# A change to a kernel

A Trainium2 kernel in raw Bass for eight cores. Each change is traced through the code before it is run; then its result is given, and at the end why.

## The inputs

From the reference program:

~~~python
D_MODEL = 1024
BATCH = 32
SEQ = 2048
DEPTH = 1
DEC_BATCH = 32
DEC_SEQ = 32
PAST_LEN = 4096
CHUNK = 64
D_MIX = D_MODEL
D_LRU = D_MIX // 2
D_CONV = D_MIX - D_LRU
LRU_HEADS = 8
LRU_HEAD_DIM = D_LRU // LRU_HEADS
LRU_CONV_W = 4
LRU_C = 8.0
CM_KERNEL = 31
D_FF = ((8 * D_MODEL // 3 + 127) // 128) * 128
N_MOD = 9
EPS = 1e-6
ADA_SCALE = 0.02
kernel_name = "hybrid_rglru_conformer_stream_step"
def setup_inputs(seed: int = 0) -> dict:
    key = jax.random.key(seed)
    ks = jax.random.split(key, 40)
    def nrm(k, shape, scale):
        return jax.random.normal(k, shape, jnp.float32) * scale
    def gain(k, shape):
        return 1.0 + 0.1 * jax.random.normal(k, shape, jnp.float32)
    u = jax.random.uniform(ks[21], (DEPTH, D_LRU), jnp.float32, minval=0.9, maxval=0.999)
    a_base = u ** (1.0 / LRU_C)
    lru_lambda = jnp.log(a_base) - jnp.log1p(-a_base)
    return {
        "x_prompt": nrm(ks[0], (BATCH, SEQ, D_MODEL), 1.0),
        "x_sample": nrm(ks[1], (DEC_BATCH, DEC_SEQ, D_MODEL), 1.0),
        "state_lru_h": nrm(ks[2], (DEPTH, DEC_BATCH, D_LRU), 0.5),
        "state_lru_conv": nrm(ks[3], (DEPTH, DEC_BATCH, LRU_CONV_W - 1, D_LRU), 1.0),
        "state_cm_conv": nrm(ks[4], (DEPTH, DEC_BATCH, CM_KERNEL - 1, D_CONV), 1.0),
        "c_prompt": nrm(ks[5], (BATCH, D_MODEL), 1.0),
        "c_sample": nrm(ks[6], (DEC_BATCH, D_MODEL), 1.0),
        "w_ada": nrm(ks[7], (DEPTH, D_MODEL, N_MOD * D_MODEL), ADA_SCALE),
        "b_ada": nrm(ks[8], (DEPTH, N_MOD * D_MODEL), 0.01),
        "ffn1_g": gain(ks[9], (DEPTH, D_MODEL)),
        "ffn1_wg": nrm(ks[10], (DEPTH, D_MODEL, D_FF), D_MODEL ** -0.5),
        "ffn1_wu": nrm(ks[11], (DEPTH, D_MODEL, D_FF), D_MODEL ** -0.5),
        "ffn1_wd": nrm(ks[12], (DEPTH, D_FF, D_MODEL), D_FF ** -0.5),
        "mix_g": gain(ks[13], (DEPTH, D_MODEL)),
        "w_in": nrm(ks[14], (DEPTH, D_MODEL, 2 * D_LRU + 2 * D_CONV), D_MODEL ** -0.5),
        "lru_conv_w": nrm(ks[15], (DEPTH, LRU_CONV_W, D_LRU), LRU_CONV_W ** -0.5),
        "lru_conv_b": nrm(ks[16], (DEPTH, D_LRU), 0.01),
        "lru_wa": nrm(ks[17], (DEPTH, LRU_HEADS, LRU_HEAD_DIM, LRU_HEAD_DIM), LRU_HEAD_DIM ** -0.5),
        "lru_ba": nrm(ks[18], (DEPTH, D_LRU), 0.01),
        "lru_wx": nrm(ks[19], (DEPTH, LRU_HEADS, LRU_HEAD_DIM, LRU_HEAD_DIM), LRU_HEAD_DIM ** -0.5),
        "lru_bx": nrm(ks[20], (DEPTH, D_LRU), 0.01),
        "lru_lambda": lru_lambda,
        "cm_dw_w": nrm(ks[22], (DEPTH, CM_KERNEL, D_CONV), CM_KERNEL ** -0.5),
        "cm_dw_b": nrm(ks[23], (DEPTH, D_CONV), 0.01),
        "cm_ln_g": gain(ks[24], (DEPTH, D_CONV)),
        "cm_ln_b": nrm(ks[25], (DEPTH, D_CONV), 0.01),
        "out_g_lru": gain(ks[26], (DEPTH, D_LRU)),
        "out_g_conv": gain(ks[27], (DEPTH, D_CONV)),
        "w_out": nrm(ks[28], (DEPTH, D_MIX, D_MODEL), D_MIX ** -0.5),
        "ffn2_g": gain(ks[29], (DEPTH, D_MODEL)),
        "ffn2_wg": nrm(ks[30], (DEPTH, D_MODEL, D_FF), D_MODEL ** -0.5),
        "ffn2_wu": nrm(ks[31], (DEPTH, D_MODEL, D_FF), D_MODEL ** -0.5),
        "ffn2_wd": nrm(ks[32], (DEPTH, D_FF, D_MODEL), D_FF ** -0.5),
        "final_g": gain(ks[33], (D_MODEL,)),
    }
~~~

## The kernel

This version passes the check below. Parts that the changes do not touch are left out, as marked.

~~~python
import contextlib
import numpy as np
import concourse.bass as bass
import concourse.mybir as mybir
from concourse.bass_utils import run_bass_kernel_spmd
F32 = mybir.dt.float32
BF16 = mybir.dt.bfloat16
AF = mybir.ActivationFunctionType
ALU = mybir.AluOpType
NCORES = 8
D = 1024
DFF = 2816
NJ = DFF // 128
DL = 512
SEQ = 2048
DSEQ = 32
NPT = 4 * SEQ
NST = 4 * DSEQ
NTOK = NPT + NST
NSEQ = 8
EPS = 1e-6
TINY = 1e-18
NT = 512
NTILE = 17
NRES = 14
NSLOT = 2 * NTILE - NRES
RING = 4
KINDS = [1, 0, 2, 4, 3, 5, 7, 6, 8]
SETS = dict(silu="silu_and_others", gelu="gelu_apprx_tanh_and_others", ln="natural_log_exp_and_others")
TAB = 9 * 8 + 3 * 8 + 8 + 4 * 44 + 4 * 16
def ntok(t):
    return NT if t < 15 else 384 if t == 15 else 256
def col0(t):
    return NT * t if t <= 15 else 8064
def segs(t):
    if t < 16:
        return [(min(t // 4, 3), 0, ntok(t), 0)]
    return [(3, 0, 128, 0)] + [(4 + i, 128 + 32 * i, 32, 1 + i) for i in range(4)]
def fresh(t):
    return t < 16 and t % 4 == 0
def ends(t):
    return t in (3, 7, 11, 16)
def cu_width(t):
    return 30 * len(segs(t)) + ntok(t)
def pass1(q):
    out = []
    for u in range(NJ):
        out.append(("gu", q, u))
        if q and u == 0:
            out.append(("xsplit", q - 1))
        if q and u == 1:
            out.append(("xstat", q - 1))
        if 3 <= u <= 17 and u % 2:
            out.append(("fs", q + 1, (u - 3) // 2))
        if 1 <= q <= 12 and u in (7, 13):
            out.append(("mods", 12 + 2 * (q - 1) + (u == 13)))
        if u == 19:
            out.append(("fsplit", q + 1))
        if u == 20:
            out.append(("fstat", q + 1))
    out += [("ln",), ("frs", q + 1)]
    if q == NRES - 1:
        out.append(("lrsf", 0))
    out += [("fh", q + 1, 0), ("fh", q + 1, 1)]
    for n in range(8):
        out.append(("dn", q, n))
        if n + 2 < 8:
            out.append(("fh", q + 1, n + 2))
    out.append(("silu",))
    return out
def slot(s):
    q = NRES + s
    tf = q + 1 if q + 1 < NTILE else None
    t = s if s < NTILE else None
    m0 = s - 1 if 0 <= s - 1 < NTILE else None
    m1 = s - 2 if 0 <= s - 2 < NTILE else None
    at = [[] for _ in range(NJ)]
    at[0].append(("xsplit", q - 1))
    at[1] += [("ln",), ("xstat", q - 1)]
    if m1 is not None:
        at[1].append(("l2", m1))
    at[1].append(("silu",))
    if q - 1 >= NTILE:
        at[2] += [("y", q - 1 - NTILE, k) for k in range(8)]
    if m1 is not None:
        at[3] += [("mtl", m1, c) for c in range(4)]
        at[4] += [("mtc", m1, c) for c in range(4)]
        for n in range(8):
            at[6 + n].append(("wo", m1, n))
            at[6 + n].append(("x2s", m1, n))
    if m0 is not None:
        for c in range(4):
            at[6 + 3 * c].insert(0, ("cn", m0, c))
            at[3 + 3 * c].append(("zc", m0, c))
            at[7 + 3 * c].append(("lnq", m0, c))
            at[13 + c].append(("yb", m0, c))
            at[14 + c].append(("g", m0, c))
    if tf is not None:
        for k in range(8):
            at[3 + 2 * k].append(("fs", tf, k))
        at[19].append(("fsplit", tf))
        at[20].append(("fstat", tf))
    if t is not None:
        for k in range(8):
            at[13 + k].append(("front", t, k))
    if m1 is not None:
        at[16].append(("x2split", m1))
        at[18].append(("x2stat", m1))
    if m0 is not None:
        at[18].append(("lns", m0))
        at[19].append(("lnv", m0))
    out = []
    for u in range(NJ):
        out.append(("gu", q, u))
# ... lines 115 to 120 left out
    if m1 is not None:
        out.append(("lx2", m1))
        h = [("h2", m1, k) for k in range(8)]
    if m0 is not None:
        out.append(("lln", m0))
    if s + 1 < NTILE:
        out.append(("lrsf", s + 1))
    M = m0 is not None
    beside = [[] for _ in range(9)]
    if M:
        beside[0] += [("asA", m0, 0), ("asA", m0, 1)]
    beside[0] += h[0:2]
    if M:
        beside[0] += [("asM", m0, 0)]
    beside[1] += h[2:4]
    if M:
        beside[1] += [("asB", m0, 0), ("asA", m0, 2), ("asM", m0, 1), ("asB", m0, 1), ("asA", m0, 3)]
    beside[2] += h[4:6]
    if M:
        beside[2] += [("b", m0, 0), ("asM", m0, 2), ("b", m0, 1), ("asB", m0, 2), ("asM", m0, 3), ("asB", m0, 3)]
    beside[3] += h[6:8]
    if M:
        beside[3] += [("lnm", m0, 0), ("lnm", m0, 1), ("b", m0, 2), ("scan", m0, 0), ("b", m0, 3), ("gelu",)]
        beside[4] += [("gel", m0, c) for c in range(4)]
        beside[4] += [("lo", m0, 0), ("scan", m0, 1), ("lnm", m0, 2), ("lnm", m0, 3), ("silu",)]
        beside[5] += [("csil", m0, 0), ("csil", m0, 1), ("csq", m0, 0), ("scan", m0, 2), ("lo", m0, 1)]
        beside[6] += [("csil", m0, 2), ("csq", m0, 1), ("lsq", m0, 0), ("scan", m0, 3), ("lo", m0, 2), ("csil", m0, 3)]
        beside[7] += [("csq", m0, 2), ("lsq", m0, 1), ("lo", m0, 3), ("csq", m0, 3), ("lsq", m0, 2)]
        beside[8] += [("lsq", m0, 3)]
    else:
        beside[3].append(("silu",))
    if t is not None:
        for c in range(4):
            beside[5 + c].insert(0, ("zl", t, c))
            beside[5 + c].append(("cv4", t, c))
    if M:
        beside[8].append(("lst", m0))
    for n in range(8):
        out += beside[n] + [("dn", q, n)]
    return out + beside[8]
ORDER = []
for _q in range(NRES):
    ORDER += pass1(_q)
for _s in range(NSLOT):
    ORDER += slot(_s)
ORDER += [("xsplit", 2 * NTILE - 1), ("ln",), ("xstat", 2 * NTILE - 1)]
ORDER += [("y", NTILE - 1, k) for k in range(8)]
BANK = {}
XW = {}
SQ = {}
AD = {}
HL = {}
_bn = [0] * 8
_hlb = []
def _bank(b, *key):
    BANK[key] = (b, _bn[b])
    _bn[b] += 1
def _square(key, k):
    SQ[key] = len(SQ)
    if k:
        AD[key] = len(AD)
XSTORE = {}
_xst = [0, 0, 0]
HEAD = [("mods", u) for u in range(8)] + [("fs", 0, k) for k in range(8)] + [("fsplit", 0), ("fstat", 0)]
HEAD += [("mods", u) for u in range(8, 12)]
for _st in HEAD + ORDER:
    _k, _a = _st[0], _st[1:]
    if _k == "mods":
        _bank(7, "mods", *_a)
    elif _k in ("zl", "zc"):
# ... lines 191 to 199 left out
    elif _k in ("fstat", "xstat", "x2stat"):
        _bank(4, _k, *_a)
    elif _k in ("lns", "lst"):
        _bank(6, _k, 0, *_a)
        _bank(7, _k, 1, *_a)
    if _k in ("fsplit", "xsplit", "x2split"):
# ... lines 206 to 210 left out
    if _k in ("wo", "front", "dn"):
        XW[_st] = len(XW)
    if _k == "dn" and _a[0] < NTILE:
        _i = XW[_st] % 3
        _xst[_i] += 1
        XSTORE[_a] = (_i, _xst[_i])
    if _k in ("fs", "dn", "x2s", "lnq", "csq", "lsq"):
        _square(_st, _a[1])
XWORDER = sorted(XW, key=XW.get)
HLORDER = sorted(HL, key=HL.get)
SPLITS = [k for k in HLORDER if k[0] not in ("lns", "lst")]
def hl_bank(key):
    if key[0] in ("lns", "lst"):
        return BANK[key[0], 1, key[1]]
    return BANK[key]
class Own:
    def __init__(self, eng, sem):
        self.eng, self.sem, self.n = eng, sem, 0
    def step(self, ins):
        ins.then_inc(self.sem, 1)
        self.n += 1
        return self.n
    def wait(self, v=None):
        self.eng.wait_ge(self.sem, self.n if v is None else v)
def build_program():
    nc = bass.Bass("TRN2", target_bir_lowering=False)
    es = contextlib.ExitStack()
    base = nc.sbuf_base + 31 & ~31
    def din(name, shape):
        return nc.dram_tensor(name, list(shape), F32, kind="ExternalInput").ap()
    def dout(name, shape):
        return nc.dram_tensor(name, list(shape), F32, kind="ExternalOutput").ap()
    def dint(name, shape, dt=F32):
        return nc.dram_tensor(name, list(shape), dt, kind="Internal").ap()
    def sem(name):
        return es.enter_context(nc.semaphore(name))
# ... lines 247 to 264 left out
    WB = [dint("wb%d" % i, [33, 128, 2112], BF16)[:, :, 0:2048] for i in (1, 2)]
# ... lines 266 to 269 left out
    PS = [es.enter_context(nc.psum_tensor("ps%d" % i, [128, 512], F32)) for i in range(8)]
    def sb(name, shape, dt, off):
        return nc.alloc_sbuf_tensor_at(name, list(shape), dt, offset=base + off)
    def size(shape, dt):
        return int(np.prod(shape[1:])) * (2 if dt == BF16 else 4)
    class Lay:
        def __init__(self, off):
            self.off = off
        def __call__(self, name, shape, dt):
            o = self.off
            self.off += (size(shape, dt) + 31) & ~31
            assert base + self.off <= nc.sbuf_usable_end, (name, self.off)
            return sb(name, shape, dt, o)
    OV = 90112 + 45056
# ... lines 284 to 286 left out
    L = Lay(0)
# ... lines 288 to 296 left out
    MT = sb("MT", [128, 8, NT], BF16, o)
    iy = L("iy", [128, 4, NT], F32)
    gl = L("gl", [128, 4, NT], F32)
    v = L("v", [128, 4, NT], F32)
    R = L("R", [128, 4, 540], BF16)
    LX = L("LX", [128, 516], F32)
    CU = L("CU", [128, 544], BF16)
    yb = L("yb", [128, NT], BF16)
    rsM = L("rsM", [128, NT], F32)
# ... lines 306 to 308 left out
    LCO = L("LCO", [128, 4, NSEQ, 3], F32)
    LHO = L("LHO", [128, 4, NSEQ], F32)
    assert L.off <= OV, L.off
    L = Lay(OV)
    hT = L("hT", [128, 8, NT], BF16)
    aT = L("aT", [128, NJ, NT], BF16)
    X = L("X", [128, 8, NT], F32)
    sg = [L("sg%d" % i, [128, NT], BF16) for i in range(2)]
    xw = [L("xw%d" % i, [128, NT], F32) for i in range(3)]
    S1 = L("S1", [128, NT], F32)
    o = L.off
    S2 = L("S2", [128, NT], F32)
# ... lines 321 to 324 left out
    rsB = L("rsB", [128, NT], F32)
    slab1 = sb("slab11", [128, 8, 256], BF16, o)
    rsA = L("rsA", [128, NT], F32)
# ... lines 328 to 331 left out
    MOD = L("MOD", [128, 9, 8, NSEQ], F32)
# ... lines 333 to 336 left out
    LXH = L("LXH", [128, 4, 15], F32)
    CUH = L("CUH", [128, 4, 150], BF16)
    zc = L("zc", [128, 32], F32)
    epsc = L("epsc", [128, 1], F32)
    onec = L("onec", [128, 1], F32)
    T = [tC, rsB]
# ... lines 343 to 347 left out
    def vs(c, i):
        return v5[:, c, i:i + 1]
# ... lines 350 to 369 left out
    s_g, s_u, s_sg, s_at, s_wd, s_dn, s_dne = [sem("s_" + n) for n in ("g", "u", "sg", "at", "wd", "dn", "dne")]
    s_sq, s_add, s_vs, s_hl = sem("s_sq"), sem("s_add"), sem("s_vs"), sem("s_hl")
    s_rsA, s_h, s_rsF, s_fr = sem("s_rsA"), sem("s_h"), sem("s_rsF"), sem("s_fr")
    s_rsC, s_tr, s_a, s_am, s_be, s_b, s_sc, s_hs = [sem("s_" + n) for n in ("rsC", "tr", "a", "am", "be", "b", "sc", "hs")]
    s_gl, s_lo, s_lm, s_ln, s_cs, s_cv, s_yb, s_ix = [sem("s_" + n) for n in ("gl", "lo", "lm", "ln", "cs", "cv", "yb", "ix")]
    s_mt, s_l2, s_fin, s_y, s_cmo = sem("s_mt"), sem("s_l2"), sem("s_fin"), sem("s_y"), sem("s_cmo")
    s_act, s_dve, s_pool = sem("s_act"), sem("s_dve"), sem("s_pool")
    def MODS(n):
        return 4 * n
    def hl_ready(e, key):
        if key[0] == "lns":
            e.wait_ge(s_vs, 3 * key[1] + 3)
            e.wait_ge(s_add, AD["lnq", key[1], 3] + 1)
        elif key[0] == "lst":
            e.wait_ge(s_add, AD["csq", key[1], 3] + 1)
            e.wait_ge(s_add, AD["lsq", key[1], 3] + 1)
        else:
            e.wait_ge(s_hl, 2 * SPLITS.index(key) + 2)
    def hl_free(e, key):
        if HL[key]:
            b, n = hl_bank(HLORDER[HL[key] - 1])
            e.wait_ge(s_full[b], n + 1)
    def xw_ready(e, st):
        e.wait_ge(d_xw[XW[st] % 3], 16 * (XW[st] // 3 + 1))
    def x1_stored(e, t, n):
        i, c = XSTORE[t, n]
        e.wait_ge(d_xst[i], 16 * c)
    block = es.enter_context(nc.Block())
    @block.tensor
    def _(e):
        def take(b, *key):
            n = BANK[key][1]
            if n:
                e.wait_ge(s_ev[b], n)
            return PS[b]
        def piece(q, p):
            P = 33 * (q - NRES) + p
            e.wait_ge(d_w[P % RING], 16 * (P // RING + 1))
            return ring[P % RING]
# ... lines 409 to 451 left out
        def mods(u):
            P = take(7, "mods", u)
# ... lines 454 to 467 left out
        def pair(key, t):
            nt = ntok(t)
            hl_ready(e, key)
            P = take(4, *key)
            e.matmul(P[:, 0:nt], lhsT=ones[:], rhs=hl[0][:, 0:nt], start=True, stop=False)
            e.matmul(P[:, 0:nt], lhsT=ones[:], rhs=hl[1][:, 0:nt], start=False, stop=True).then_inc(s_full[4], 1)
        def two(key):
            nt = ntok(key[1])
            hl_ready(e, key)
            for i in range(2):
                P = take(6 + i, key[0], i, key[1])
                e.matmul(P[:, 0:nt], lhsT=ones[:], rhs=hl[i][:, 0:nt], start=True, stop=True).then_inc(s_full[6 + i], 1)
        def zmm(b, name, i, t, c, col):
            nt = ntok(t)
            P = take(b, name, i, t, c)
            for k in range(8):
                ins = e.matmul(P[:, 0:nt], lhsT=Win[:, col, k, :], rhs=hTm[:, k, 0:nt], start=(k == 0), stop=(k == 7))
            ins.then_inc(s_full[b], 1)
        def cn(m, c):
            w = cu_width(m) - 30
            e.wait_ge(d_R[m % 2][c], 256 * (m // 2 + 1))
            P = take(6, "cn", m, c)
            for k in range(8):
                for g in range(4):
                    ins = e.matmul(P[32 * g:32 * g + 32, 0:w], lhsT=Wcv[:, 4 * c + g, k, :], rhs=R[:, g, 4 * k:4 * k + w],
                                   start=(k == 0), stop=(k == 7))
            ins.then_inc(s_full[6], 1)
        def wo(m, n):
            nt = ntok(m)
            if n == 0:
                e.wait_ge(s_mt, 8 * m + 8)
            P = take(4 + n % 2, "wo", m, n)
            for k in range(8):
                ins = e.matmul(P[:, 0:nt], lhsT=Wout[:, n, k, :], rhs=MT[:, k, 0:nt], start=(k == 0), stop=(k == 7))
            ins.then_inc(s_full[4 + n % 2], 1)
        e.wait_ge(s_cT, 1)
        e.wait_ge(s_con, 1)
        for st in HEAD + ORDER:
# ... lines 506 to 534 left out
            elif k == "g":
# ... lines 536 to 539 left out
                for i in range(2):
                    P = take(4 + i, "g", i, m, c)
# ... lines 542 to 544 left out
    def _(e):
        own = Own(e, s_act)
        def full(b, *key):
            e.wait_ge(s_full[b], BANK[key][1] + 1)
            return PS[b]
        def square(st, src, nt, S):
            if st[2] == 0:
                dst = S
            else:
                dst = sq[AD[st] % 2]
                if AD[st] >= 2:
                    e.wait_ge(s_add, AD[st] - 1)
            e.activation(out=dst[:, 0:nt], in_=src, func=AF.Square).then_inc(s_sq, 1)
        def split_done(key):
            e.wait_ge(s_hl, 2 * SPLITS.index(key) + 2)
        def root(dst, b, key, n, nt, done):
            P = full(b, *key)
            e.activation(out=dst[:, 0:nt], in_=P[:, 0:nt], func=AF.Ln, scale=1.0 / n, bias=epsc[:, 0:1]).then_inc(s_ev[b], 1)
            e.wait_ge(s_ev[b], BANK[key][1] + 1)
            e.activation(out=dst[:, 0:nt], in_=dst[:, 0:nt], func=AF.Exp, scale=-0.5).then_inc(done, 1)
# ... lines 565 to 570 left out
        own.step(e.activation(out=der[:, :, 2], in_=v5[:, :, 7], func=AF.Exp, scale=-1.0))
        own.wait()
        e.activation(out=der[:, :, 2], in_=der[:, :, 2], func=AF.Ln, bias=onec[:, 0:1]).then_inc(s_der, 1)
        for st in HEAD + [("ln",), ("frs", 0), ("silu",)] + ORDER:
# ... lines 575 to 591 left out
            elif k == "frs":
                t = a[0]
                if t:
                    e.wait_ge(s_h, 8 * t)
                if t >= 2:
                    e.wait_ge(d_row, 16 * (t - 1))
                root(rsA, 4, ("fstat", t), D, ntok(t), s_rsA)
            elif k == "lx2":
                m = a[0]
                e.wait_ge(s_h, 8 * (m + NTILE))
                if m == 0:
                    e.wait_ge(d_row, 16 * (NTILE - 1))
                elif m == 1:
                    e.wait_ge(d_row, 16 * NTILE)
                root(rsA, 4, ("x2stat", m), D, ntok(m), s_rsA)
            elif k == "dn":
                q, n = a
                t = q % NTILE
                nt, c0 = ntok(t), col0(t)
                e.wait_ge(s_dne, 8 * q + n + 1)
                if n == 0 and q:
                    split_done(("xstat", q - 1))
                if q < NTILE:
                    i = XW[st] % 3
                    square(st, xw[i][:, 0:nt], nt, S2)
                    e.dma_start(out=x1[:, n, c0:c0 + nt], in_=xw[i][:, 0:nt]).then_inc(d_xst[i], 16)
                else:
                    square(st, X[:, n, 0:nt], nt, S2)
            elif k == "x2s":
                m, n = a
                nt, c0 = ntok(m), col0(m)
                e.wait_ge(s_ev[4 + n % 2], BANK["wo", m, n][1] + 1)
                if n == 0:
                    e.wait_ge(s_add, AD["csq", m, 3] + 1)
                square(st, X[:, n, 0:nt], nt, S1)
                e.dma_start(out=x2[:, n, c0:c0 + nt], in_=X[:, n, 0:nt]).then_inc(d_x2[n], 16)
            elif k == "lln":
                m, nt = a[0], ntok(a[0])
                e.wait_ge(s_ev[7], BANK["lns", 1, m][1] + 1)
                own.step(e.activation(out=rsC[:, 0:nt], in_=rsC[:, 0:nt], func=AF.Ln, bias=epsc[:, 0:1]))
                own.wait()
                e.activation(out=rsC[:, 0:nt], in_=rsC[:, 0:nt], func=AF.Exp, scale=-0.5).then_inc(s_rsC, 1)
            elif k == "lrsf":
                t, nt = a[0], ntok(a[0])
# ... lines 636 to 679 left out
            elif k == "zl":
                t, c = a
                nt = ntok(t)
                P = full(4, "zl", 0, t, c)
# ... lines 684 to 691 left out
                P = full(5, "zl", 1, t, c)
# ... lines 693 to 695 left out
            elif k == "zc":
                m, c = a
                P = full(6, "zc", 0, m, c)
# ... lines 699 to 704 left out
            elif k == "cn":
                m, c = a
                P = full(6, "cn", m, c)
# ... lines 708 to 713 left out
            elif k == "yb":
                m, c = a
                e.wait_ge(s_cv, 4 * m + c + 1)
                if m or c:
                    b, n = BANK["g", 1, *((m, c - 1) if c else (m - 1, 3))]
                    e.wait_ge(s_full[b], n + 1)
                e.activation(out=yb[:, 0:ntok(m)], in_=iy[:, c, 0:ntok(m)], func=AF.Copy).then_inc(s_yb, 1)
            elif k == "g":
                m, c = a
                nt = ntok(m)
                P = full(4, "g", 0, m, c)
                if c == 0:
                    e.wait_ge(s_der, 4)
                    if m:
                        e.wait_ge(s_full[5], BANK["wo", m - 1, 7][1] + 1)
                e.activation(out=tr[:, c, 0:nt], in_=P[:, 0:nt], func=AF.Tanh, scale=0.5, bias=der[:, c, 0:1]).then_inc(s_ev[4], 1)
                P = full(5, "g", 1, m, c)
                e.activation(out=P[:, 0:nt], in_=P[:, 0:nt], func=AF.Tanh, scale=0.5, bias=der[:, c, 1:2]).then_inc(s_ix, 1)
            elif k == "xstat" and a[0] >= NTILE:
                t = a[0] - NTILE
                if t:
                    e.wait_ge(s_y, 8 * t)
                root(rsB, 4, st, D, ntok(t), s_fin)
            elif k == "l2":
                m, nt = a[0], ntok(a[0])
                root(rsM, 6, ("lst", 0, m), DL, nt, s_l2)
                root(rsC, 7, ("lst", 1, m), DL, nt, s_l2)
    @block.vector
    def _(e):
        own = Own(e, s_dve)
        def full(b, *key):
            e.wait_ge(s_full[b], BANK[key][1] + 1)
            return PS[b]
        def split(st, S, key, nt, last):
            e.wait_ge(s_add, AD[last] + 1)
            hl_free(e, key)
            i = 2 * SPLITS.index(key)
            e.tensor_copy(out=hl[0][:, 0:nt], in_=S[:, 0:nt]).then_inc(s_hl, 1)
            e.wait_ge(s_hl, i + 1)
            e.tensor_tensor(out=hl[1][:, 0:nt], in0=S[:, 0:nt], in1=hl[0][:, 0:nt], op=ALU.subtract).then_inc(s_hl, 1)
        def modulated(dst, src, rs, k, t, A, B, done):
            for (s, c0, n, h) in segs(t):
                ins = e.scalar_tensor_tensor(out=src[:, c0:c0 + n], in0=src[:, c0:c0 + n], scalar=MOD[:, A, k, s:s + 1],
                                             in1=rs[:, c0:c0 + n], op0=ALU.mult, op1=ALU.mult)
            own.step(ins)
            own.wait()
            for (s, c0, n, h) in segs(t):
                ins = e.tensor_scalar(out=dst[:, k, c0:c0 + n], in0=src[:, c0:c0 + n], scalar1=MOD[:, B, k, s:s + 1],
                                      scalar2=None, op0=ALU.add)
            ins.then_inc(done, 1)
        def mods(u):
            kd, qt = KINDS[u // 4], u % 4
            P = full(7, "mods", u)
            for c in range(2):
                C = 2 * qt + c
# ... lines 769 to 777 left out
        def mods_done(n):
            e.wait_ge(s_ev[7], 4 * n)
# ... lines 780 to 788 left out
        for i in range(2):
            own.step(e.tensor_scalar(out=der[:, :, i], in0=v5[:, :, 5 + i], scalar1=0.5, scalar2=None, op0=ALU.mult))
        own.wait()
        e.sem_inc(s_der, 1)
        e.wait_ge(d_cmh, 16)
        e.tensor_scalar(out=CUH[:, :, 30:150], in0=cmh[:], scalar1=2.0, scalar2=None, op0=ALU.mult).then_inc(s_der, 1)
        e.wait_ge(s_der, 3)
        e.tensor_scalar(out=der[:, :, 3], in0=der[:, :, 2], scalar1=-4.0, scalar2=None, op0=ALU.mult).then_inc(s_der, 1)
        for st in HEAD + [("fh", 0, c) for c in range(8)] + ORDER:
            k, a = st[0], st[1:]
            if k == "mods":
                mods(*a)
            elif k == "gu":
# ... lines 802 to 805 left out
                e.tensor_tensor(out=aT[:, u, 0:nt], in0=PS[2 * (u % 2) + 1][:, 0:nt], in1=sg[J % 2][:, 0:nt],
                                op=ALU.mult).then_inc(s_at, 1)
            elif k == "fsplit":
                split(st, S1, ("fstat", a[0]), ntok(a[0]), ("fs", a[0], 7))
            elif k == "xsplit":
                split(st, S2, ("xstat", a[0]), ntok(a[0] % NTILE), ("dn", a[0], 7))
            elif k == "x2split":
                split(st, S1, ("x2stat", a[0]), ntok(a[0]), ("x2s", a[0], 7))
            elif k == "fh":
# ... lines 815 to 821 left out
            elif k == "h2":
# ... lines 823 to 825 left out
                    e.wait_ge(s_u, NJ * (NTILE + m))
                    mods_done(8)
                e.wait_ge(d_x2[c], 16 * (m + 1))
                modulated(hT, X[:, c, :], rsA, c, m, 7, 6, s_h)
            elif k == "front":
                t, c = a
                if c == 0:
# ... lines 833 to 839 left out
            elif k == "dn":
                q, n = a
                t = q % NTILE
                P = PS[n % 4]
# ... lines 844 to 846 left out
                if n == 0:
                    mods_done(3 if q < NTILE else 9)
                if q >= NTILE:
                    e.wait_ge(s_h, 8 * (q + 1) if q + 1 < 2 * NTILE else 8 * q)
                for (s, c0, n_, h) in segs(t):
                    out = w[:, c0:c0 + n_] if q < NTILE else X[:, n, c0:c0 + n_]
                    ins = e.scalar_tensor_tensor(out=out, in0=P[:, c0:c0 + n_], scalar=MOD[:, 2 if q < NTILE else 8, n, s:s + 1],
                                                 in1=w[:, c0:c0 + n_], op0=ALU.mult, op1=ALU.add)
                ins.then_inc(s_dne, 1)
            elif k == "xstat" and a[0] < NTILE:
                t = a[0]
                P = full(4, *st)
                e.wait_ge(s_h, 8 * (t + 1))
                if t:
                    e.wait_ge(d_row, 16 * t)
                e.tensor_copy(out=rsA[0:1, 0:ntok(t)], in_=P[0:1, 0:ntok(t)]).then_inc(s_ev[4], 1)
            elif k == "lnv":
                m, nt = a[0], ntok(a[0])
                P = full(6, "lns", 0, m)
                e.tensor_scalar(out=rsM[:, 0:nt], in0=P[:, 0:nt], scalar1=1.0 / DL, scalar2=None, op0=ALU.mult).then_inc(s_ev[6], 1)
                e.wait_ge(s_ev[6], BANK["lns", 0, m][1] + 1)
                own.step(e.tensor_tensor(out=rsC[:, 0:nt], in0=rsM[:, 0:nt], in1=rsM[:, 0:nt], op=ALU.mult))
                own.wait()
                P = full(7, "lns", 1, m)
                e.scalar_tensor_tensor(out=rsC[:, 0:nt], in0=P[:, 0:nt], scalar=1.0 / DL, in1=rsC[:, 0:nt],
                                       op0=ALU.mult, op1=ALU.subtract).then_inc(s_ev[7], 1)
            elif k == "asM":
# ... lines 874 to 878 left out
                own.step(e.scalar_tensor_tensor(out=T[c % 2][:, 0:nt], in0=tr[:, c, 0:nt], scalar=-0.25, in1=tr[:, c, 0:nt],
                                                op0=ALU.mult, op1=ALU.mult))
                own.wait()
                e.tensor_scalar(out=T[c % 2][:, 0:nt], in0=T[c % 2][:, 0:nt], scalar1=0.25, scalar2=TINY,
                                op0=ALU.add, op1=ALU.max).then_inc(s_am, 1)
            elif k == "scan":
                m, c = a
# ... lines 886 to 897 left out
            elif k == "lnm":
                m, c = a
                nt = ntok(m)
                e.wait_ge(s_lm, 4 * m + c + 1)
                e.wait_ge(s_rsC, m + 1)
                e.tensor_tensor(out=v[:, c, 0:nt], in0=v[:, c, 0:nt], in1=rsC[:, 0:nt], op=ALU.mult).then_inc(s_ln, 1)
            elif k == "cv4":
                t, c = a
                e.wait_ge(s_ev[4], BANK["zl", 0, t, c][1] + 1)
                for (s, c0, n, h) in segs(t):
                    o = c0 + 3 * h
# ... lines 909 to 911 left out
                for i in range(4):
# ... lines 913 to 920 left out
                    if i < 3:
                        own.step(ins)
                        own.wait()
                ins.then_inc(s_cv, 1)
            elif k == "zc":
                m, c = a
                I = 4 * m + c
# ... lines 928 to 939 left out
                P = full(7, "zc", 1, m, c)
# ... lines 941 to 962 left out
            elif k == "g":
                m, c = a
                nt = ntok(m)
                P = PS[5]
# ... lines 967 to 984 left out
            elif k == "wo":
                m, n = a
                P = full(4 + n % 2, "wo", m, n)
# ... lines 988 to 1007 left out
    def _(e):
        def add(st, S, nt, out=None):
            e.wait_ge(s_sq, SQ[st] + 1)
            if AD[st]:
                e.wait_ge(s_add, AD[st])
            out = S if out is None else out
            e.tensor_tensor(out=out[:, 0:nt], in0=S[:, 0:nt], in1=sq[AD[st] % 2][:, 0:nt], op=ALU.add).then_inc(s_add, 1)
        def slab(u):
            kd, qt = KINDS[u // 4], u % 4
            if u < 11:
                sl, d = slab0[u], d_slab0[u]
            elif u == 11:
                sl, d = slab0[0], d_slab0[0]
                e.wait_ge(s_full[7], BANK["mods", 0][1] + 1)
            else:
                sl, d = slab1, d_slab1
                if u > 12:
                    e.wait_ge(s_full[7], BANK["mods", u - 1][1] + 1)
            e.dma_start(out=sl[:], in_=wad[kd, qt].rearrange("p (k n) -> p k n", k=8)).then_inc(d, 16)
        def cast(n):
            i, d = (n + 33) % 48, d_cast[n % 4]
            if n >= 4:
                e.wait_ge(d, 16 * (n // 4))
            if i < 22:
                dst, src = WB[1][i], wgu[1][i]
            elif i < 33:
                j = i - 22
                dst, src = WB[1][i], wdd[1][:, 2048 * j:2048 * j + 2048]
            elif i < 41:
                j = i - 33
                dst, src = winb[j], wind[:, 2048 * j:2048 * j + 2048]
            elif i < 45:
                j = i - 41
                dst, src = woutb[j], woutd[:, 2048 * j:2048 * j + 2048]
            elif i < 47:
                j = i - 45
                dst, src = wcvb[j], wcvd[:, 2048 * j:2048 * j + 2048]
            else:
                dst, src = wabb, wabd
            e.dma_start(out=dst, in_=src).then_inc(d, 16)
# ... lines 1048 to 1065 left out
        for st in ORDER:
# ... lines 1067 to 1073 left out
                if 1 <= q < 13 and u in (2, 8, 14, 18) and ncast < 48:
                    cast(ncast)
                    ncast += 1
            elif k in ("fs", "dn", "x2s") and a[1]:
                add(st, S2 if k == "dn" else S1, ntok(a[0] % NTILE))
            elif k == "lnq" and a[1]:
                m, c = a
                nt = ntok(m)
# ... lines 1082 to 1091 left out
                e.tensor_tensor(out=dst[:, 0:nt], in0=v[:, 0, 0:nt] if c == 1 else rsM[:, 0:nt], in1=v[:, c, 0:nt],
                                op=ALU.add).then_inc(s_vs, 1)
                add(st, S3, nt, hl[1] if c == 3 else None)
            elif k in ("csq", "lsq") and a[1]:
# ... lines 1096 to 1098 left out
            elif k == "b":
                m, c = a
                nt = ntok(m)
                e.wait_ge(s_be, 4 * m + c + 1)
                e.wait_ge(s_ev[5], BANK["g", 1, m, c][1] + 1)
                e.tensor_tensor(out=iy[:, c, 0:nt], in0=iy[:, c, 0:nt], in1=T[c % 2][:, 0:nt], op=ALU.mult).then_inc(s_b, 1)
            elif k == "lnm":
                m, c = a
                nt = ntok(m)
                e.wait_ge(s_rsC, m + 1)
                e.tensor_tensor(out=v[:, c, 0:nt], in0=v[:, c, 0:nt], in1=rsM[:, 0:nt], op=ALU.subtract).then_inc(s_lm, 1)
            elif k == "lo":
                m, c = a
                nt = ntok(m)
                e.wait_ge(s_hs, 4 * m + c + 1)
                e.wait_ge(s_gl, 4 * m + c + 1)
                e.tensor_tensor(out=tr[:, c, 0:nt], in0=tr[:, c, 0:nt], in1=gl[:, c, 0:nt], op=ALU.mult).then_inc(s_lo, 1)
    @block.sync
    def _(e):
        def loadX(t):
            nt, c0 = ntok(t), col0(t)
            if t:
                e.wait_ge(s_h, 8 * t)
            for c in range(8):
                e.dma_start(out=X[:, c, 0:nt], in_=xT[:, c, c0:c0 + nt]).then_inc(d_X[c // 4], 16)
        def load_xw(i):
            if i >= len(XWORDER):
                return
            if i >= 3:
                k, t, n = XWORDER[i - 3]
                if k == "dn" and t < NTILE:
                    e.wait_ge(s_sq, SQ[k, t, n] + 1)
                    x1_stored(e, t, n)
                elif k == "dn":
                    e.wait_ge(s_dne, 8 * t + n + 1)
# ... lines 1134 to 1166 left out
        def copy_w(i):
            if i < NJ:
                e.dma_start(out=WB[0][i], in_=Wgu1[:, i].rearrange("p a k n -> p (a k n)")).then_inc(d_copy, 16)
            else:
                j = i - NJ
                e.dma_start(out=WB[0][i], in_=Wd1[:, 16 * j:16 * j + 16].rearrange("p b n -> p (b n)")).then_inc(d_copy, 16)
        def load_rsF(t):
            nt, c0 = ntok(t), col0(t)
            e.wait_ge(d_row, 16 * (t + 1))
            if t:
                e.wait_ge(s_fr, 8 * t)
            else:
                e.wait_ge(s_u, NJ * NRES)
            e.dma_start(out=rsF[:, 0:nt], in_=rsd[0, c0:c0 + nt].partition_broadcast(128)).then_inc(d_rsF, 16)
# ... lines 1181 to 1188 left out
        for st in ORDER:
# ... lines 1190 to 1234 left out
            elif k == "xstat" and a[0] < NTILE:
# ... lines 1236 to 1238 left out
                e.wait_ge(s_ev[b], n + 1)
                e.dma_start(out=rsd[0:1, c0:c0 + nt], in_=rsA[0:1, 0:nt]).then_inc(d_row, 16)
            elif k == "y":
                t, c = a
                nt, c0 = ntok(t), col0(t)
                e.wait_ge(s_y, 8 * t + c + 1)
                e.dma_start(out=yT[:, c, c0:c0 + nt], in_=X[:, c, 0:nt]).then_inc(d_y[c], 16)
            elif k == "zc":
                m, c = a
                w = cu_width(m) - 2
                b, n = BANK["zc", 1, m, c]
# ... lines 1250 to 1256 left out
                if ends(m):
# ... lines 1258 to 1261 left out
                    e.dma_start(out=o_cm[:, c, s:s + nh, :], in_=cmo[:, 0:nh, :]).then_inc(d_cmo, 16)
        e.wait_ge(s_cv, 4 * NTILE)
        e.wait_ge(s_hs, 4 * NTILE)
        e.dma_start(out=o_lc, in_=LCO[:].rearrange("p c s r -> p (c s r)")).then_inc(d_fin, 16)
# ... lines 1266 to 1274 left out
    def gu(g, u):
        a = np.stack([f(g)[0].reshape(8, 128, NJ, 128), f(u)[0].reshape(8, 128, NJ, 128)])
        return np.ascontiguousarray(a.transpose(3, 2, 0, 1, 4)).reshape(NJ, 128, 2048)
    def down(w):
        return np.ascontiguousarray(f(w)[0].reshape(NJ, 128, 8, 128).transpose(1, 2, 0, 3)).reshape(128, 8 * NJ * 128)
    def chan(a):
        r = a.shape[0]
        return np.ascontiguousarray(a.reshape(r, 4, 128).transpose(2, 1, 0)).reshape(128, 4 * r)
    def chan8(a):
        r = a.shape[0]
        return np.ascontiguousarray(a.reshape(r, 8, 128).transpose(2, 0, 1)).reshape(128, 8 * r)
# ... lines 1286 to 1318 left out
    cs = f(inp['c_sample'])
# ... lines 1320 to 1328 left out
        cv = np.concatenate([cp[s], cs[s]], axis=0)
# ... lines 1330 to 1332 left out
def kernel(**inputs):
# ... lines 1334 to 1336 left out
    R = res.results
    def back(r, name, n):
        return r[name].reshape(128, 4, NSEQ, n).transpose(2, 3, 1, 0).reshape(NSEQ, n, DL)
# ... lines 1340 to 1350 left out
~~~

## The check

Each version is built for the chip and then run in the instruction-level simulator with its race detector on. The run must end, and the outputs must be finite and agree with the reference within bounds. A version can fail by a data race, a semaphore race, a deadlock, NaN or inf, wrong values, a read of memory that it has not written, or a refusal by the build. The simulator fills memory that was never written with NaN and refuses most reads of bytes that still belong to an earlier tile.

## Change 1, to the kernel above

~~~diff
--- before.py
+++ after.py
@@ -63,7 +63,7 @@
         out.append(("lrsf", 0))
     out += [("fh", q + 1, 0), ("fh", q + 1, 1)]
     for n in range(8):
-        out.append(("dn", q, n))
+        out += [("dn", q, n), ("dq", q, n)]
         if n + 2 < 8:
             out.append(("fh", q + 1, n + 2))
     out.append(("silu",))
@@ -74,27 +74,51 @@
     t = s if s < NTILE else None
     m0 = s - 1 if 0 <= s - 1 < NTILE else None
     m1 = s - 2 if 0 <= s - 2 < NTILE else None
+    F = q - 1 >= NTILE
     at = [[] for _ in range(NJ)]
+    if m1 is not None:
+        at[0] += [("csq", m1, 0), ("csq", m1, 1), ("lsq", m1, 0), ("lsq", m1, 1)]
     at[0].append(("xsplit", q - 1))
-    at[1] += [("ln",), ("xstat", q - 1)]
+    at[1].append(("xstat", q - 1))
     if m1 is not None:
-        at[1].append(("l2", m1))
-    at[1].append(("silu",))
-    if q - 1 >= NTILE:
-        at[2] += [("y", q - 1 - NTILE, k) for k in range(8)]
+        at[1] += [("csq", m1, 2), ("lsq", m1, 2), ("csq", m1, 3), ("lsq", m1, 3)]
+        at[2].append(("lst", m1))
+    if F or m1 is not None:
+        at[2].append(("ln",))
+        if F:
+            at[2].append(("fin", q - 1 - NTILE))
+        if m1 is not None:
+            at[2].append(("l2", m1))
+        at[2].append(("silu",))
+    if F:
+        Y = [("y", q - 1 - NTILE, k) for k in range(8)]
+        for u, a, b in ((2, 0, 3), (4, 3, 5), (5, 5, 8)):
+            at[u] += Y[a:b]
     if m1 is not None:
-        at[3] += [("mtl", m1, c) for c in range(4)]
-        at[4] += [("mtc", m1, c) for c in range(4)]
+        at[3] += [("mtl", m1, c) for c in range(4)] + [("mtc", m1, c) for c in range(4)]
         for n in range(8):
-            at[6 + n].append(("wo", m1, n))
-            at[6 + n].append(("x2s", m1, n))
+            at[6 + n] += [("wo", m1, n), ("x2s", m1, n)]
+        at[15].append(("x2split", m1))
+        at[16].append(("x2stat", m1))
     if m0 is not None:
         for c in range(4):
-            at[6 + 3 * c].insert(0, ("cn", m0, c))
-            at[3 + 3 * c].append(("zc", m0, c))
-            at[7 + 3 * c].append(("lnq", m0, c))
+            u = (0, 3, 7, 9)[c]
+            at[u].append(("zl", m0, c))
+            at[u if u != 3 else 4].append(("cv4", m0, c))
+            if c:
+                at[2 + 3 * c].append(("cn", m0, c - 1))
+                at[3 + 3 * c].append(("lnq", m0, c - 1))
+                at[2 + 3 * c].append(("zc", m0, c))
+                at[3 + 3 * c].append(("rc", m0, c))
+        at[1].append(("zc", m0, 0))
+        at[2].append(("rc", m0, 0))
+        at[14].append(("cn", m0, 3))
+        at[16].append(("lnq", m0, 3))
+        for c in range(4):
             at[13 + c].append(("yb", m0, c))
             at[14 + c].append(("g", m0, c))
+        at[18].append(("lns", m0))
+        at[19].append(("lnv", m0))
     if tf is not None:
         for k in range(8):
             at[3 + 2 * k].append(("fs", tf, k))
@@ -102,13 +126,7 @@
         at[20].append(("fstat", tf))
     if t is not None:
         for k in range(8):
-            at[13 + k].append(("front", t, k))
-    if m1 is not None:
-        at[16].append(("x2split", m1))
-        at[18].append(("x2stat", m1))
-    if m0 is not None:
-        at[18].append(("lns", m0))
-        at[19].append(("lnv", m0))
+            at[12 + k].append(("front", t, k))
     out = []
     for u in range(NJ):
         out.append(("gu", q, u))
@@ -121,49 +139,37 @@
     if m1 is not None:
         out.append(("lx2", m1))
         h = [("h2", m1, k) for k in range(8)]
+    hb = [("hb",) + x[1:] for x in h if x[0] == "h2"]
+    lr = [("lrsf", s + 1)] if s + 1 < NTILE else []
+    beside = [[] for _ in range(9)]
+    for n in range(4):
+        beside[n] += h[2 * n:2 * n + 2]
     if m0 is not None:
-        out.append(("lln", m0))
-    if s + 1 < NTILE:
-        out.append(("lrsf", s + 1))
-    M = m0 is not None
-    beside = [[] for _ in range(9)]
-    if M:
-        beside[0] += [("asA", m0, 0), ("asA", m0, 1)]
-    beside[0] += h[0:2]
-    if M:
-        beside[0] += [("asM", m0, 0)]
-    beside[1] += h[2:4]
-    if M:
-        beside[1] += [("asB", m0, 0), ("asA", m0, 2), ("asM", m0, 1), ("asB", m0, 1), ("asA", m0, 3)]
-    beside[2] += h[4:6]
-    if M:
-        beside[2] += [("b", m0, 0), ("asM", m0, 2), ("b", m0, 1), ("asB", m0, 2), ("asM", m0, 3), ("asB", m0, 3)]
-    beside[3] += h[6:8]
-    if M:
-        beside[3] += [("lnm", m0, 0), ("lnm", m0, 1), ("b", m0, 2), ("scan", m0, 0), ("b", m0, 3), ("gelu",)]
-        beside[4] += [("gel", m0, c) for c in range(4)]
-        beside[4] += [("lo", m0, 0), ("scan", m0, 1), ("lnm", m0, 2), ("lnm", m0, 3), ("silu",)]
-        beside[5] += [("csil", m0, 0), ("csil", m0, 1), ("csq", m0, 0), ("scan", m0, 2), ("lo", m0, 1)]
-        beside[6] += [("csil", m0, 2), ("csq", m0, 1), ("lsq", m0, 0), ("scan", m0, 3), ("lo", m0, 2), ("csil", m0, 3)]
-        beside[7] += [("csq", m0, 2), ("lsq", m0, 1), ("lo", m0, 3), ("csq", m0, 3), ("lsq", m0, 2)]
-        beside[8] += [("lsq", m0, 3)]
+        beside[0] += [("asA", m0, 0), ("asA", m0, 1), ("lln", m0), ("asM", m0, 0)] + hb[0:1]
+        beside[1] += [("asB", m0, 0), ("asA", m0, 2), ("asM", m0, 1)] + hb[1:3] + [("b", m0, 0), ("asB", m0, 1), ("asA", m0, 3)]
+        beside[2] += [("asM", m0, 2), ("b", m0, 1), ("asB", m0, 2)] + hb[3:5] + [("asM", m0, 3), ("asB", m0, 3)]
+        beside[3] += [("scan", m0, 0), ("b", m0, 2)] + hb[5:7] + lr + [("gelu",), ("b", m0, 3)]
+        beside[4] += [("lnm", m0, 0), ("lnm", m0, 1)] + [("gel", m0, c) for c in range(4)]
+        beside[4] += hb[7:] + [("lo", m0, 0), ("scan", m0, 1), ("silu",)]
+        beside[5] += [("csil", m0, 0), ("csil", m0, 1), ("lo", m0, 1), ("lnm", m0, 2), ("scan", m0, 2)]
+        beside[6] += [("csil", m0, 2), ("lo", m0, 2), ("lnm", m0, 3), ("scan", m0, 3)]
+        beside[7] += [("csil", m0, 3), ("lo", m0, 3)]
     else:
-        beside[3].append(("silu",))
-    if t is not None:
-        for c in range(4):
-            beside[5 + c].insert(0, ("zl", t, c))
-            beside[5 + c].append(("cv4", t, c))
-    if M:
-        beside[8].append(("lst", m0))
+        for n in range(4):
+            beside[n] += hb[2 * n:2 * n + 2]
+        beside[3] += lr + [("silu",)]
     for n in range(8):
-        out += beside[n] + [("dn", q, n)]
-    return out + beside[8]
+        out += beside[n]
+        if n:
+            out.append(("dq", q, n - 1))
+        out.append(("dn", q, n))
+    return out + [("dq", q, 7)]
 ORDER = []
 for _q in range(NRES):
     ORDER += pass1(_q)
 for _s in range(NSLOT):
     ORDER += slot(_s)
-ORDER += [("xsplit", 2 * NTILE - 1), ("ln",), ("xstat", 2 * NTILE - 1)]
+ORDER += [("xsplit", 2 * NTILE - 1), ("ln",), ("xstat", 2 * NTILE - 1), ("fin", NTILE - 1)]
 ORDER += [("y", NTILE - 1, k) for k in range(8)]
 BANK = {}
 XW = {}
@@ -214,7 +220,7 @@
         _i = XW[_st] % 3
         _xst[_i] += 1
         XSTORE[_a] = (_i, _xst[_i])
-    if _k in ("fs", "dn", "x2s", "lnq", "csq", "lsq"):
+    if _k in ("fs", "dq", "x2s", "lnq", "csq", "lsq"):
         _square(_st, _a[1])
 XWORDER = sorted(XW, key=XW.get)
 HLORDER = sorted(HL, key=HL.get)
@@ -371,7 +377,7 @@
     s_sq, s_add, s_vs, s_hl = sem("s_sq"), sem("s_add"), sem("s_vs"), sem("s_hl")
     s_rsA, s_h, s_rsF, s_fr = sem("s_rsA"), sem("s_h"), sem("s_rsF"), sem("s_fr")
     s_rsC, s_tr, s_a, s_am, s_be, s_b, s_sc, s_hs = [sem("s_" + n) for n in ("rsC", "tr", "a", "am", "be", "b", "sc", "hs")]
-    s_gl, s_lo, s_lm, s_ln, s_cs, s_cv, s_yb, s_ix = [sem("s_" + n) for n in ("gl", "lo", "lm", "ln", "cs", "cv", "yb", "ix")]
+    s_gl, s_lo, s_hm, s_ln, s_cs, s_cv, s_yb, s_ix = [sem("s_" + n) for n in ("gl", "lo", "hm", "ln", "cs", "cv", "yb", "ix")]
     s_mt, s_l2, s_fin, s_y, s_cmo = sem("s_mt"), sem("s_l2"), sem("s_fin"), sem("s_y"), sem("s_cmo")
     s_act, s_dve, s_pool = sem("s_act"), sem("s_dve"), sem("s_pool")
     def MODS(n):
@@ -604,7 +610,7 @@
                 elif m == 1:
                     e.wait_ge(d_row, 16 * NTILE)
                 root(rsA, 4, ("x2stat", m), D, ntok(m), s_rsA)
-            elif k == "dn":
+            elif k == "dq":
                 q, n = a
                 t = q % NTILE
                 nt, c0 = ntok(t), col0(t)
@@ -612,7 +618,7 @@
                 if n == 0 and q:
                     split_done(("xstat", q - 1))
                 if q < NTILE:
-                    i = XW[st] % 3
+                    i = XW["dn", q, n] % 3
                     square(st, xw[i][:, 0:nt], nt, S2)
                     e.dma_start(out=x1[:, n, c0:c0 + nt], in_=xw[i][:, 0:nt]).then_inc(d_xst[i], 16)
                 else:
@@ -729,11 +735,18 @@
                 e.activation(out=tr[:, c, 0:nt], in_=P[:, 0:nt], func=AF.Tanh, scale=0.5, bias=der[:, c, 0:1]).then_inc(s_ev[4], 1)
                 P = full(5, "g", 1, m, c)
                 e.activation(out=P[:, 0:nt], in_=P[:, 0:nt], func=AF.Tanh, scale=0.5, bias=der[:, c, 1:2]).then_inc(s_ix, 1)
-            elif k == "xstat" and a[0] >= NTILE:
-                t = a[0] - NTILE
+            elif k == "hb":
+                m, c = a
+                e.wait_ge(s_hm, 8 * m + c + 1)
+                for (s, c0, n, h) in segs(m):
+                    ins = e.activation(out=hT[:, c, c0:c0 + n], in_=X[:, c, c0:c0 + n], func=AF.Identity,
+                                       bias=MOD[:, 6, c, s:s + 1])
+                ins.then_inc(s_h, 1)
+            elif k == "fin":
+                t = a[0]
                 if t:
                     e.wait_ge(s_y, 8 * t)
-                root(rsB, 4, st, D, ntok(t), s_fin)
+                root(rsB, 4, ("xstat", t + NTILE), D, ntok(t), s_fin)
             elif k == "l2":
                 m, nt = a[0], ntok(a[0])
                 root(rsM, 6, ("lst", 0, m), DL, nt, s_l2)
@@ -808,7 +821,7 @@
             elif k == "fsplit":
                 split(st, S1, ("fstat", a[0]), ntok(a[0]), ("fs", a[0], 7))
             elif k == "xsplit":
-                split(st, S2, ("xstat", a[0]), ntok(a[0] % NTILE), ("dn", a[0], 7))
+                split(st, S2, ("xstat", a[0]), ntok(a[0] % NTILE), ("dq", a[0], 7))
             elif k == "x2split":
                 split(st, S1, ("x2stat", a[0]), ntok(a[0]), ("x2s", a[0], 7))
             elif k == "fh":
@@ -826,7 +839,10 @@
                     e.wait_ge(s_u, NJ * (NTILE + m))
                     mods_done(8)
                 e.wait_ge(d_x2[c], 16 * (m + 1))
-                modulated(hT, X[:, c, :], rsA, c, m, 7, 6, s_h)
+                for (s, c0, n, h) in segs(m):
+                    ins = e.scalar_tensor_tensor(out=X[:, c, c0:c0 + n], in0=X[:, c, c0:c0 + n], scalar=MOD[:, 7, c, s:s + 1],
+                                                 in1=rsA[:, c0:c0 + n], op0=ALU.mult, op1=ALU.mult)
+                ins.then_inc(s_hm, 1)
             elif k == "front":
                 t, c = a
                 if c == 0:
@@ -847,7 +863,7 @@
                 if n == 0:
                     mods_done(3 if q < NTILE else 9)
                 if q >= NTILE:
-                    e.wait_ge(s_h, 8 * (q + 1) if q + 1 < 2 * NTILE else 8 * q)
+                    e.wait_ge(s_h, 8 * (q + 1) + n + 1 if q + 1 < 2 * NTILE else 8 * (q + 1))
                 for (s, c0, n_, h) in segs(t):
                     out = w[:, c0:c0 + n_] if q < NTILE else X[:, n, c0:c0 + n_]
                     ins = e.scalar_tensor_tensor(out=out, in0=P[:, c0:c0 + n_], scalar=MOD[:, 2 if q < NTILE else 8, n, s:s + 1],
@@ -898,8 +914,10 @@
             elif k == "lnm":
                 m, c = a
                 nt = ntok(m)
-                e.wait_ge(s_lm, 4 * m + c + 1)
-                e.wait_ge(s_rsC, m + 1)
+                if c == 0:
+                    e.wait_ge(s_rsC, m + 1)
+                own.step(e.tensor_tensor(out=v[:, c, 0:nt], in0=v[:, c, 0:nt], in1=rsM[:, 0:nt], op=ALU.subtract))
+                own.wait()
                 e.tensor_tensor(out=v[:, c, 0:nt], in0=v[:, c, 0:nt], in1=rsC[:, 0:nt], op=ALU.mult).then_inc(s_ln, 1)
             elif k == "cv4":
                 t, c = a
@@ -1074,8 +1092,8 @@
                 if 1 <= q < 13 and u in (2, 8, 14, 18) and ncast < 48:
                     cast(ncast)
                     ncast += 1
-            elif k in ("fs", "dn", "x2s") and a[1]:
-                add(st, S2 if k == "dn" else S1, ntok(a[0] % NTILE))
+            elif k in ("fs", "dq", "x2s") and a[1]:
+                add(st, S2 if k == "dq" else S1, ntok(a[0] % NTILE))
             elif k == "lnq" and a[1]:
                 m, c = a
                 nt = ntok(m)
@@ -1102,11 +1120,6 @@
                 e.wait_ge(s_be, 4 * m + c + 1)
                 e.wait_ge(s_ev[5], BANK["g", 1, m, c][1] + 1)
                 e.tensor_tensor(out=iy[:, c, 0:nt], in0=iy[:, c, 0:nt], in1=T[c % 2][:, 0:nt], op=ALU.mult).then_inc(s_b, 1)
-            elif k == "lnm":
-                m, c = a
-                nt = ntok(m)
-                e.wait_ge(s_rsC, m + 1)
-                e.tensor_tensor(out=v[:, c, 0:nt], in0=v[:, c, 0:nt], in1=rsM[:, 0:nt], op=ALU.subtract).then_inc(s_lm, 1)
             elif k == "lo":
                 m, c = a
                 nt = ntok(m)
@@ -1127,7 +1140,7 @@
             if i >= 3:
                 k, t, n = XWORDER[i - 3]
                 if k == "dn" and t < NTILE:
-                    e.wait_ge(s_sq, SQ[k, t, n] + 1)
+                    e.wait_ge(s_sq, SQ["dq", t, n] + 1)
                     x1_stored(e, t, n)
                 elif k == "dn":
                     e.wait_ge(s_dne, 8 * t + n + 1)
@@ -1243,7 +1256,7 @@
                 nt, c0 = ntok(t), col0(t)
                 e.wait_ge(s_y, 8 * t + c + 1)
                 e.dma_start(out=yT[:, c, c0:c0 + nt], in_=X[:, c, 0:nt]).then_inc(d_y[c], 16)
-            elif k == "zc":
+            elif k == "rc":
                 m, c = a
                 w = cu_width(m) - 2
                 b, n = BANK["zc", 1, m, c]
~~~

### Trace

1. The hunks in order:
- pass1: `("dq", q, n)` follows each `("dn", q, n)`.
- slot, gu part: `csq`, `lsq` and `lst` of m1 move into the next slot. `zl`/`cv4` are now for m0. `zc` is split into `zc` and `rc`, `fin` is split from `xstat`, and y, mtc, cn, lnq, x2split, x2stat and front change place (banks 4 to 7, hl, S1, S3, CU, R, hTm).
- slot, down part: the `beside` lists are rebuilt, with `hb` and the late `dq`.
- Tail of ORDER: `fin` is added. `_square` is keyed on `dq`.
- Semaphores: `s_lm` goes and `s_hm` comes.
- Scalar engine: dn becomes dq, and hb and fin appear. Vector engine: xsplit key, h2 without its add, new s_h count in dn, lnm in two steps. Pool: dq key, lnm removed. Sync: SQ key, zc becomes rc.

2. dn/dq. The scalar branch reads `i = XW["dn", q, n] % 3`, and XW is still filled for `dn`, so the name exists. SQ and AD are filled for `dq`, and `square`, `add`, `split` and `load_xw` use that key. In pass1 dq directly follows dn. In a slot, dq(q, n-1) stands after beside[n] and before dn(q, n). It waits for `s_dne` of dn(q, n-1), which is earlier on the vector queue, so no cycle arises.

3. h2/hb and s_h. For slot s, q = 14+s and m1 = q-16. Tiles 0..16 give s_h = 136; hb of m1 raises it from 8*(17+m1) = 8*(q+1) to 8*(q+2).
- Trip q=17, n=0: the wait is 145, met by hb(1,0) in beside[0].
- Trip q=25, n=3: 212, met by hb(9,3) in beside[2].
- q=32, n=7: 272, met by hb(16,7) in beside[4].
- q=33: 8*34 = 272, already there.

Can vector and scalar increments of s_h mix? The last fh belongs to tile 16 in slot 1, and lx2(0) waits for `8 * (m + NTILE)` = 136 before rsA is made. h2 and hb follow from there, so they do not mix.

The hb operands are legal: X in SBUF fp32, bias `MOD[:, 6, c, s:s + 1]` a per-partition scalar, output bf16. Identity is a filler of every table set according to the Trainium skill's ScalarE: Activation LUTs page, so the ln and gelu phases both serve it. MOD kind 6 is covered by `mods_done(8)` ahead of s_hm.

4. rsA is rewritten by xstat(16) in slot 3 after h2(0, 7) read it. Is that ordered, now that h2 no longer waits on itself? hb(0,7) waits for s_hm = 8 on the scalar engine, then dq(16,7) raises s_sq, Pool raises s_add, and xsplit(16) waits for that before xstat. The chain is complete.

5. lnm. Pool's subtraction moves to the vector engine, with `own.step` and `own.wait` between the two writes of v[:, c]. Readers of v (lnq on Pool and scalar) precede: lns waits for s_vs and s_add, lnv follows, lln waits for s_ev[7], and lnm at c == 0 waits for s_rsC. rsM is next overwritten by l2, which stands after csil; csil's waits are in left-out lines.

6. zl for m0. hTm of tile m0 was written in the previous slot. In this slot zl stands in at[0,3,7,9], zc in at[1,5,8,11], front(t, 0) in at[12]. The last zc still follows the last zl on TensorE, where matmuls complete in program order. Front's own wait is left out. cn(c-1) precedes zc(c) in at[5], at[8] and at[11], as cn and zc stood before; rc(c) follows zc(c).

7. csq/lsq/lst. xsplit is at the end of the squares in at[0], xstat first in at[1], then csq 3 and lsq 3, then lst in at[2]. How HL registers lst is left out. If it is registered at `lst`, it follows xstat, and hl is freed by xstat's matmuls. No cycle shows in the printed lines.

8. Bank 4, step by step in a slot with m0 and m1 (slot 2: m0=1, m1=0, q=16). Users in order:
- at[0] zl(1,0); at[1] xstat(15), released on the vector engine in its xstat branch; at[3], at[7], at[9] zl 1..3.
- at[6], at[8], at[10], at[12] wo n = 0, 2, 4, 6.
- at[14] g(1,0), at[15] g(1,1).
- at[16]: `at[16].append(("x2stat", m1))` is executed in the m1 block, before the m0 loop appends `at[14 + c].append(("g", m0, c))`. So x2stat(0) stands ahead of g(1,2).
- at[17] g(1,3).

In the code before, x2stat was in at[18], after g(1,3) in at[17].

9. Who releases x2stat's use of bank 4? `root(rsA, 4, ("x2stat", m), ...)` in lx2, whose first activation does `.then_inc(s_ev[b], 1)`. lx2 is appended by `out.append(("lx2", m1))` after the loop over gu, so it follows every at[u]. No printed vector branch releases x2stat; the vector xstat branch tests `k == "xstat"` only.

Can g(1,2) run before that? TensorE does `P = take(4 + i, "g", i, m, c)`, and `take` waits for `s_ev[b]` ≥ n, the number of earlier users of bank 4 including x2stat(0). Each user is released once, so without x2stat the count stops at n-1. TensorE stops there.

On the scalar engine, g(1,2) does `P = full(4, "g", 0, m, c)`, waiting for s_full[4] of that same user. It stands before lx2 in the scalar queue. The Trainium skill's PSUM page calls the ScalarE queue strict FIFO, so lx2 cannot pass it. Thus TensorE g(1,2) waits for scalar lx2(0), lx2 stands behind scalar g(1,2), and that waits for TensorE g(1,2).

10. Could the left-out lines 115 to 120 in slot undo this? They lie between `out.append(("gu", q, u))` and `if m1 is not None: out.append(("lx2", m1))`, and the diff leaves them alone. Within them lx2 is not yet in `out`, so g(1,2) precedes lx2 for any use of at[u] there that keeps its order. The bank table is also filled from that order, so x2stat precedes g(1,2) in BANK.

11. Remaining places: fstat in at[20] is released by frs after the loop, and no bank 4 user follows it within the loop. The xstat of q-1 ≥ 17 is released by fin in at[2], before zl(m0,1) in at[3]; that order holds. lns in at[18] follows cn 3 in at[14] on bank 6.

12. Weighing: hb, lnm, dq and the zl move hold on the printed lines. The bank 4 cycle of step 9 arises in slot 2 on every schedule. The forecast is that the run stops in slot 2, with TensorE waiting for bank 4 at g(1,2), the scalar engine waiting for its result, and lx2 behind it.

Verdict before the run: it deadlocks (chance of passing: 4 in 100).

### Result

The version deadlocked.

~~~text
DeadlockException: Deadlock detected!
simulate(): machine quiescent with 5 timeline(s) still parked — deadlock:
  Core 0: PE waits for ACT, ACT waits for PE.
  Core 0: PE is stuck at I-11062 (EventSemaphore, just before kernel.py:548): s_ev4 (Sem205) is 51 and must be >= 52. ACT I-29924 (Activation, kernel.py:735) would add 1, but comes 1 instruction after I-29923, where ACT is stuck; 220 more instructions would add to it.
  Core 0: ACT is stuck at I-29923 (EventSemaphore, just before kernel.py:735): s_full4 (Sem201) is 52 and must be >= 53. PE I-11063 (Matmult, kernel.py:548) would add 1, but comes 1 instruction after I-11062, where PE is stuck; 219 more instructions would add to it.
  Core 0: DVE is stuck at I-38129 (EventSemaphore, just before kernel.py:987): s_ix (Sem239) is 6 and must be >= 7. ACT I-29926 (Activation, kernel.py:737) would add 1, but comes 3 instructions after I-29923, where ACT is stuck; 61 more instructions would add to it.
  Core 0: SP is stuck at I-48500 (EventSemaphore, just before kernel.py:1162): s_fr (Sem223) is 20 and must be >= 21. DVE I-38135 (TensorScalarPtr, kernel.py:774) would add 1, but comes 6 instructions after I-38129, where DVE is stuck; 115 more instructions would add to it.
  Core 0: PL is stuck at I-45707 (EventSemaphore, just before kernel.py:1122): s_be (Sem228) is 4 and must be >= 5. ACT I-29971 (Activation, kernel.py:658) would add 1, but comes 48 instructions after I-29923, where ACT is stuck; 63 more instructions would add to it.
~~~

## Trying a fix

Step 9 found this. s_ix at 6 identifies g(1,2); its bank 4 wait reads 51 of 52, the missing release being x2stat(0)'s in lx2, while ACT waits for s_full4 at 53. x2stat must follow g(1,3), as at[18] supplies without moving x2split or lx2.

~~~diff
--- before.py
+++ after.py
@@ -100,5 +100,5 @@
             at[6 + n] += [("wo", m1, n), ("x2s", m1, n)]
         at[15].append(("x2split", m1))
-        at[16].append(("x2stat", m1))
+        at[18].append(("x2stat", m1))
     if m0 is not None:
         for c in range(4):
~~~

With x2stat in at[18], g(1,3) in at[17] no longer needs its release, and no later bank 4 user precedes lx2, since fstat is absent when m1 exists. The m1 block appends x2stat before lns, keeping the hl order; Pool's lnq in at[16] may wait for x2stat, which needs nothing behind it. Left-out waits after the moved zl, csq and rc steps that stand behind the stop in slot 2 were hidden by the deadlock and remain the main risk. Chance of passing: 66 in 100.

The patched version passed the check.

The run confirms that moving `x2stat` alone is enough, in the simulator; the patched version was not run on a chip. The patch cures the fault. It gives up the earlier place of `x2stat`, which returns to `at[18]`, while `x2split` stays in `at[15]`, so `hl` may be held for more steps. `at[17]` would also do, appended after the m0 loop. What the forecast says of Pool's `lnq` waiting rests on left-out lines.

## Why change 1 failed

The deciding rule is in the code: `take` waits until every earlier user of the bank has been released. A release may therefore not stand, on its own engine, behind an instruction that needs a later user of that bank. Before the change, `x2stat` in `at[18]` came after the last `g`, and no bank 4 user stood between it and `lx2`.

A chip would hang likewise (not run): these are real semaphore waits, and the skill's PSUM page calls ScalarE's queue strict FIFO.

The trace in hindsight. The forecast was right, by the real cause. Steps 8 and 9 decided it: the order of users in `at[16]`, then the release in `lx2`. Step 7 (where HL registers `lst`), part of step 5 (csil's waits) and part of step 6 (front's own wait) rest on left-out lines, and each says so. Step 10 argues around the left-out lines of `slot`, and the message bears it out. One place in step 3 is wrong. For q=32, `s` is 18 and `m0` is None, so the `else` branch puts hb(16,7) in beside[3], not in beside[4]; the count of 272 is still met before dn(32,7). The failing run stopped in slot 2, before the waits of step 3 for q >= 17; the patched version keeps those lines, so its pass settles them for the simulator.

To carry over. When a per-slot schedule is reordered, list each PSUM bank's users in the new order and check that the instruction releasing each user does not stand, on its own engine, behind one that needs a later user of that bank.
